# A change to a kernel

A Trainium2 kernel in Tile. Each change is traced through the code before it is run; then its result is given, and at the end why.

## The inputs

From the reference program:

~~~python
D_MODEL = 2048
BATCH = 1
SEQ = 1024
DEPTH = 1
N_META = 16
D_ATTN = D_MODEL // 2
D_LRU = D_MODEL // 2
N_HEADS = 8
HEAD_DIM = D_ATTN // (2 * N_HEADS)
V_DIM = 2 * HEAD_DIM
N_LRU_BLOCKS = 8
LRU_BLOCK = D_LRU // N_LRU_BLOCKS
CONV_WIDTH = 4
LRU_C = 8.0
N_BUCKETS = 32
MAX_DISTANCE = 128
Q_BLOCK = 128
NORM_EPS = 1e-6
SUBLN_EPS = 1e-5
D_IN = 4 * D_ATTN + 2 * D_LRU
NEG_INF = -1e30
kernel_name = "hymba_diffattn_rglru_block"
_first_inputs = setup_inputs
_narrow_inputs = setup_inputs
~~~

The reference program's inputs, by name, type and shape:

~~~text
x: float32 [1, 1024, 2048]
meta_tokens: float32 [16, 2048]
rel_bias: float32 [32, 8]
norm_g: float32 [1, 2048]
w_in: float32 [1, 2048, 6144]
conv_w: float32 [1, 4, 1024]
conv_b: float32 [1, 1024]
w_a: float32 [1, 8, 128, 128]
b_a: float32 [1, 1024]
w_x: float32 [1, 8, 128, 128]
b_x: float32 [1, 1024]
lru_lambda: float32 [1, 1024]
lam_q1: float32 [1, 64]
lam_k1: float32 [1, 64]
lam_q2: float32 [1, 64]
lam_k2: float32 [1, 64]
subln_g: float32 [1, 128]
w_out: float32 [1, 2048, 2048]
final_g: float32 [2048]
~~~

## The kernel

This version passes the check below. Lines that stand in the diff are not repeated here, as marked.

~~~python
import math
from contextlib import ExitStack
import numpy as np
import concourse.bass as bass
import concourse.tile as tile
from concourse import mybir
from concourse.masks import make_identity
F32 = mybir.dt.float32
F32R = mybir.dt.float32r
AF = mybir.ActivationFunctionType
ALU = mybir.AluOpType
AX = mybir.AxisListType
PSUM = bass.MemoryType.PSUM
DRAM = bass.MemoryType.DRAM
P = 128
D = 2048
SEQ = 1024
META = 16
KT = D // P
H = 8
HD = 64
HALF = 512
LA = META + HALF
T_ALL = META + SEQ
NB = 32
VEC = 383
NEG = -1e30
EPS = 1e-6
SUB_EPS = 1e-5
LAM_INIT = 0.8 - 0.6 * math.exp(-0.3 * 0)
M_Q, M_K, M_V, M_GA, M_U, M_GR = 0, 8, 16, 24, 32, 40
def score_chunks(t):
    s = 144 + 128 * t
    if s <= 512:
        return [(0, s)]
    if s <= 656:
        return [(0, s - 256), (s - 256, 256)]
    if s - 512 <= 512:
        return [(0, s - 512), (s - 512, 512)]
    h = (s - 512) // 2
    return [(0, h), (h, h), (s - 512, 512)]
def score_regions(t):
    s = 144 + 128 * t
    near = max(0, s - 256)
    out = []
    for ci, (c0, w) in enumerate(score_chunks(t)):
        regs = []
        if c0 < near:
            regs.append((c0, min(c0 + w, near) - c0, False))
        if c0 + w > near:
            a = max(c0, near)
            regs.append((a, c0 + w - a, True))
        out.append((c0, w, regs))
    return out
class Trunk:
    def __init__(self, tc, aps):
        self.tc = tc
        self.nc = tc.nc
        self.__dict__.update(aps)
    def split(self, hi, lo, src):
# ... lines 61 to 70 stand in the diff
            lo = self.wpool.tile([P, 1024], F32R, tag="wlo", name="wlo", bufs=3)
# ... lines 72 to 114 stand in the diff
        base = LA if B else 0
        nv = 9 if B else 5
        kk = pool.tile([P, 2, nk], F32R, tag="kk", name="kk", bufs=2)
        kl = pool.tile([P, nk], F32R, tag="kl", name="kl", bufs=2)
# ... lines 119 to 183 stand in the diff
        for t in range(t0, t0 + 4):
            s_len = 144 + 128 * t
            qc = slice((t - t0) * P, (t - t0 + 1) * P)
            regs = score_regions(t)
            nr = sum(len(r) for _, _, r in regs)
            st = pool.tile([P, 16], F32, tag="st", name="st", bufs=4)
            mx = st[:, 0:2 * nr].rearrange("p (j r) -> p j r", j=2)
            nm, l, rc = st[:, 10:12], st[:, 12:14], st[:, 14:16]
            s = [pool.tile([P, smax], F32, tag="s0", name="s0", bufs=5),
                 pool.tile([P, smax], F32, tag="s1", name="s1", bufs=2)]
            for j in range(2):
# ... lines 195 to 201 stand in the diff
                                     start=False, stop=True)
                    for a, n, near in rr:
                        if near:
                            o = 256 - (s_len - a)
                            nc.vector.tensor_tensor_reduce(
                                out=s[j][:, a:a + n], in0=ps[:, a - c0:a - c0 + n], in1=toep[:, o:o + n],
                                scale=1.0, scalar=-3.0e38, op0=ALU.add, op1=ALU.max,
                                accum_out=mx[:, j, k:k + 1])
                        else:
                            nc.vector.tensor_scalar(
                                out=s[j][:, a:a + n], in0=ps[:, a - c0:a - c0 + n],
                                scalar1=self.b31[:, h:h + 1], scalar2=-3.0e38, op0=ALU.add, op1=ALU.max,
                                accum_out=mx[:, j, k:k + 1])
                        k += 1
            nc.vector.tensor_reduce(out=nm, in_=mx, axis=AX.X, op=ALU.max, negate=True)
            for j in range(2):
                nc.scalar.activation(s[j][:, :s_len], s[j][:, :s_len], AF.Exp, bias=nm[:, j:j + 1],
                                     accum_out=l[:, j:j + 1])
            nc.vector.reciprocal(out=rc, in_=l)
            nc.vector.tensor_scalar(out=rc[:, 1:2], in0=rc[:, 1:2], scalar1=self.lam[:, 0:1], scalar2=None,
                                    op0=ALU.mult)
            nc.scalar.activation(s[1][:, :s_len], s[1][:, :s_len], AF.Copy, scale=rc[:, 1:2])
# ... lines 224 to 229 stand in the diff
            nt = 4 - f
            c0, n = (0, META) if i == 0 else (META + (i - 1) * P, P)
            ps = self.ps.tile([P, 512], F32, tag="T", name="T", bufs=2)
            for t in range(f, 4):
                nc.tensor.transpose(ps[:n, (t - f) * P:(t - f + 1) * P], probs[t][:, c0:c0 + n], self.ident)
            w = nt * P
            ph = pool.tile([P, 512], F32R, tag="pth", name="pth", bufs=2)
            pl = pool.tile([P, 512], F32R, tag="ptl", name="ptl", bufs=2)
            self.split(ph[:n, :w], pl[:n, :w], ps[:n, :w])
            o = pv[:, f * P:]
# ... lines 240 to 269 stand in the diff
        return hi, lo
    def lru_part(self, b, half, pool, gw, carry):
        nc = self.nc
        n = HALF if half else LA
        par = self.lru_par[:, 8 * b:8 * b + 8]
        state = {}
        def u_sink(c0, w):
            def f(ps):
                if c0 == 0:
                    state["ue"] = ue = pool.tile([P, 3 + LA], F32, tag="ue", name="ue", bufs=1)
                    if half:
# ... lines 281 to 287 stand in the diff
        def finish():
            ue = state["ue"]
            uc = pool.tile([P, LA], F32, tag="uc", name="uc", bufs=1)[:, :n]
            nc.vector.tensor_scalar(out=uc, in0=ue[:, 3:3 + n], scalar1=par[:, 3:4], scalar2=par[:, 4:5],
                                    op0=ALU.mult, op1=ALU.add)
# ... lines 293 to 300 stand in the diff
            gates = []
# ... lines 302 to 308 stand in the diff
                    nc.tensor.matmul(ps[:, :w], lhsT=wh, rhs=ul[:, c], start=False, stop=False)
                    nc.tensor.matmul(ps[:, :w], lhsT=wl, rhs=uh[:, c], start=False, stop=True)
                    nc.scalar.activation(o[:, c], ps[:, :w], AF.Sigmoid, bias=par[:, 5 + g:6 + g])
                gates.append(o)
            r, gi = gates
            th = pool.tile([P, LA], F32, tag="th", name="th", bufs=1)[:, :n]
            nc.scalar.activation(th, r, AF.Tanh, scale=self.negc[:, b:b + 1])
            nc.scalar.activation(r, r, AF.Exp, scale=self.posc[:, b:b + 1])
            d = pool.tile([P, LA], F32, tag="dd", name="dd", bufs=2)[:, :n]
            nc.vector.tensor_scalar(out=d, in0=th, scalar1=1.0, scalar2=None, op0=ALU.add)
            nc.vector.reciprocal(out=d, in_=d)
            nc.vector.scalar_tensor_tensor(out=th, in0=th, scalar=2.0, in1=d, op0=ALU.mult, op1=ALU.mult)
            nc.scalar.activation(th, th, AF.Sqrt)
            if not half:
                nc.vector.memset(th[:, 0:1], 1.0)
            nc.vector.tensor_tensor(out=gi, in0=gi, in1=uc, op=ALU.mult)
            nc.vector.tensor_tensor(out=gi, in0=gi, in1=th, op=ALU.mult)
            nc.vector.tensor_tensor_scan(out=d, data0=r, data1=gi,
                                         initial=carry[:, 3:4] if half else 0.0,
                                         op0=ALU.mult, op1=ALU.add)
            if not half:
                nc.vector.tensor_copy(out=carry[:, 3:4], in_=d[:, n - 1:n])
# ... lines 331 to 338 stand in the diff
            self.emit_mix(pool, half, H + b, sg)
        return u_sink, g_sink
    def lru(self, b, pool, hTs, halves):
        gw = self.lru_weights(b, pool)
        if 0 in halves:
            self.carry[b] = self.const.tile([P, 4], F32, tag=f"carry{b}", name="carry")
        ujobs, gjobs = [], []
# ... lines 346 to 368 stand in the diff
        lq = pool.tile([P, 4, HD], F32, name="lq")
        nc.gpsimd.dma_start(out=lq, in_=self.lam_vecs.partition_broadcast(P))
        pr = pool.tile([P, HD], F32, name="pr")
        ls = pool.tile([P, 2], F32, name="ls")
        for i in range(2):
            nc.vector.tensor_tensor(out=pr, in0=lq[:, 2 * i, :], in1=lq[:, 2 * i + 1, :], op=ALU.mult)
            nc.vector.tensor_reduce(out=ls[:, i:i + 1], in_=pr, axis=AX.X, op=ALU.add)
        nc.scalar.activation(ls, ls, AF.Exp)
        self.lam = c.tile([P, 1], F32, name="lam")
        nc.vector.tensor_scalar(out=self.lam, in0=ls[:, 0:1], scalar1=ls[:, 1:2], scalar2=LAM_INIT,
                                op0=ALU.subtract, op1=ALU.add)
        self.b31 = c.tile([P, H], F32, name="b31")
        nc.gpsimd.dma_start(out=self.b31, in_=self.rel_bias[NB - 1].partition_broadcast(P))
        rb = pool.tile([NB, H], F32, name="rb")
        nc.gpsimd.dma_start(out=rb, in_=self.rel_bias)
        oh = pool.tile([NB + 1, VEC + 1], F32, name="oh")
        nc.gpsimd.dma_start(out=oh, in_=self.onehot)
        for h in range(H):
# ... lines 387 to 395 stand in the diff
        nc.gpsimd.dma_start(out=self.lru_par, in_=self.lru_params)
        lam = pool.tile([P, 8], F32, name="lmb")
        nc.vector.tensor_copy(out=lam, in_=self.lru_par.rearrange("p (b k) -> p b k", k=8)[:, :, 7])
        ab = pool.tile([P, 8], F32, name="lab")
        z = pool.tile([P, 8], F32, name="lz")
        z2 = pool.tile([P, 8], F32, name="lz2")
        acc = pool.tile([P, 8], F32, name="lacc")
        nc.vector.tensor_scalar(out=ab, in0=lam, scalar1=-1.0, scalar2=None, op0=ALU.mult)
        nc.vector.tensor_tensor(out=ab, in0=ab, in1=lam, op=ALU.min)
        nc.scalar.activation(z, ab, AF.Exp)
        nc.vector.tensor_scalar(out=acc, in0=z, scalar1=2.0, scalar2=None, op0=ALU.add)
        nc.vector.reciprocal(out=acc, in_=acc)
        nc.vector.tensor_tensor(out=z, in0=z, in1=acc, op=ALU.mult)
        nc.vector.tensor_tensor(out=z2, in0=z, in1=z, op=ALU.mult)
        nc.vector.memset(acc, 1.0 / 17.0)
        for k in (15, 13, 11, 9, 7, 5, 3, 1):
            nc.vector.tensor_tensor(out=acc, in0=acc, in1=z2, op=ALU.mult)
            nc.vector.tensor_scalar(out=acc, in0=acc, scalar1=1.0 / k, scalar2=None, op0=ALU.add)
        nc.vector.scalar_tensor_tensor(out=acc, in0=acc, scalar=2.0, in1=z, op0=ALU.mult, op1=ALU.mult)
        nc.vector.tensor_scalar(out=lam, in0=lam, scalar1=-1.0, scalar2=0.0, op0=ALU.mult, op1=ALU.max)
        nc.vector.tensor_tensor(out=acc, in0=acc, in1=lam, op=ALU.add)
        self.negc = c.tile([P, 8], F32, name="negc")
        self.posc = c.tile([P, 8], F32, name="posc")
        nc.vector.tensor_scalar(out=self.negc, in0=acc, scalar1=8.0, scalar2=None, op0=ALU.mult)
        nc.vector.tensor_scalar(out=self.posc, in0=acc, scalar1=-8.0, scalar2=None, op0=ALU.mult)
    def out_half(self, half, mix, ypool, g_b):
        nc = self.nc
        ys = []
        for t in range(4):
            y = ypool.tile([P, D], F32, tag="y", name="y", bufs=4)
            r = half * HALF + t * P
            nc.sync.dma_start(out=y, in_=self.x[r:r + P, :])
            ss = ypool.tile([P, 8], F32, tag="ss", name="ss", bufs=4)
            ys.append((y, ss))
# ... lines 430 to 436 stand in the diff
                    for t in range(4):
                        tk = slice(t * P, (t + 1) * P)
                        mh, ml = mix[e][:, 0, tk], mix[e][:, 1, tk]
                        nc.tensor.matmul(acc[t], lhsT=mh, rhs=wh, start=(e == 0), stop=False)
                        nc.tensor.matmul(acc[t], lhsT=mh, rhs=wl, start=False, stop=False)
                        nc.tensor.matmul(acc[t], lhsT=ml, rhs=wh, start=False, stop=(e == 15))
            for t in range(4):
                y, ss = ys[t]
                c = slice(cg * 512, (cg + 1) * 512)
                nc.vector.tensor_tensor(out=y[:, c], in0=acc[t], in1=y[:, c], op=ALU.add)
                j = ypool.tile([P, 512], F32, tag="junk", name="junk", bufs=1)
                nc.scalar.activation(j, y[:, c], AF.Square, accum_out=ss[:, cg:cg + 1])
# ... lines 449 to 460 stand in the diff
        tc, nc = self.tc, self.nc
        top = ExitStack()
        self.carry = {}
        self.const = top.enter_context(tc.tile_pool(name="const", bufs=1, side="left"))
        dram = top.enter_context(tc.tile_pool(name="dscr", bufs=1, space=DRAM))
        self.skew = [dram.tile([P, VEC + 1], F32, name=f"skew{h}") for h in range(H)]
        self.kk_d = [dram.tile([P, 2, LA], F32, name=f"kk_d{h}") for h in range(H)]
        self.kl_d = [dram.tile([P, LA], F32, name=f"kl_d{h}") for h in range(H)]
# ... lines 469 to 522 stand in the diff
                self.head(h, 1, hTB, at)
        right.close()
        ps_cm.__exit__(None, None, None)
        fin = ExitStack()
        self.ps = fin.enter_context(tc.tile_pool(name="pso", bufs=1, space=PSUM, reuse_waits="tile"))
        m1 = fin.enter_context(tc.tile_pool(name="m1", bufs=1, side="right", reuse_waits="tile"))
        yp = fin.enter_context(tc.tile_pool(name="yp", bufs=1, side="left", reuse_waits="tile"))
        m2 = fin.enter_context(tc.tile_pool(name="m2", bufs=1, side="left", reuse_waits="tile"))
        mixes = []
        for half in range(2):
            mix = []
            for e in range(16):
                if half == 1 and e < 12:
                    t = m2.tile([P, 2, HALF], F32R, name=f"mixB{e}")
                else:
                    t = m1.tile([P, 2, HALF], F32R, tag="mix", name="mix", bufs=16)
                nc.sync.dma_start(out=t.bitcast(F32), in_=self.mix_d[half][e])
                mix.append(t)
            mixes.append(mix)
            if half == 0:
                g_b = yp.tile([P, D], F32, name="fg_b")
                nc.sync.dma_start(out=g_b, in_=self.final_g.partition_broadcast(P))
            self.out_half(half, mix, yp, g_b)
        fin.close()
        top.close()
def _onehot():
    d = 255 - np.arange(VEC)
    n = np.maximum(d, 1).astype(np.float32) / np.float32(NB // 2)
    big = NB // 2 + (np.log(n) / np.float32(math.log(P / (NB // 2))) * np.float32(NB // 2)).astype(np.int32)
    bucket = np.where(np.maximum(d, 0) < NB // 2, np.maximum(d, 0), np.minimum(big, NB - 1))
    t = np.zeros((NB + 1, VEC + 1), np.float32)
    ok = d >= 0
    t[bucket[ok], np.arange(VEC)[ok]] = 1.0
    t[NB, :VEC][~ok] = NEG
    return t
def kernel(**inputs):
    import concourse.bacc as bacc
    from concourse.bass_utils import run_bass_kernel_spmd
# ... lines 561 to 572 stand in the diff
        "lru_params": par.reshape(8, 8, P).transpose(2, 1, 0).reshape(P, 64),
        "lam_vecs": np.stack([a["lam_q1"][0], a["lam_k1"][0], a["lam_q2"][0], a["lam_k2"][0]]),
        "subln_g": a["subln_g"][0].reshape(P, 1),
        "final_g": a["final_g"],
        "onehot": _onehot(),
    }
    arrays = {k: np.ascontiguousarray(v) for k, v in arrays.items()}
    nc = bacc.Bacc("TRN2", target_bir_lowering=False, num_devices=1)
# ... lines 581 to 587 stand in the diff
~~~

## The check

Each version is built for the chip and then run in the instruction-level simulator with its race detector on. The run must end, and the outputs must be finite and agree with the reference within bounds. A version can fail by a data race, a semaphore race, a deadlock, NaN or inf, wrong values, a read of memory that it has not written, or a refusal by the build. The simulator fills memory that was never written with NaN and refuses most reads of bytes that still belong to an earlier tile. Tile gives a tile its slot at its first write; tiles of one tag take their slots in the order in which the code first writes them, while other ready work may be reordered; a deadlock over slots is found when the kernel is built.

## Change 1, to the kernel above

~~~diff
--- before.py
+++ after.py
@@ -61,10 +61,20 @@
         nc = self.nc
         nc.scalar.activation(hi, src, AF.Copy)
         nc.vector.tensor_tensor(out=lo, in0=src, in1=hi.bitcast(F32), op=ALU.subtract)
-    def load_w(self, src, n=2):
+    def rsqrt(self, out, r, v, t):
+        nc = self.nc
+        nc.scalar.activation(r, v, AF.Sqrt)
+        nc.vector.reciprocal(out=r, in_=r)
+        nc.vector.tensor_tensor(out=t, in0=r, in1=r, op=ALU.mult)
+        nc.vector.tensor_tensor(out=t, in0=t, in1=v, op=ALU.mult)
+        nc.vector.tensor_scalar(out=t, in0=t, scalar1=-0.5, scalar2=1.5, op0=ALU.mult, op1=ALU.add)
+        nc.vector.tensor_tensor(out=out, in0=r, in1=t, op=ALU.mult)
+    def load_in(self, m, a, b):
+        return self.load_w(lambda i: self.w_in[m, :, i * 1024:(i + 1) * 1024], a, b)
+    def load_w(self, src, a, b):
         nc = self.nc
         out = []
-        for i in range(n):
+        for i in range(a, b):
             raw = self.wpool.tile([P, 1024], F32, tag="wraw", name="wraw", bufs=2)
             nc.sync.dma_start(out=raw, in_=src(i))
             hi = self.wpool.tile([P, 1024], F32R, tag="whi", name="whi", bufs=3)
@@ -72,43 +82,63 @@
             self.split(hi, lo, raw)
             out.append((hi, lo))
         return out
-    def proj(self, m, jobs):
-        nc = self.nc
-        ws = self.load_w(lambda i: self.w_in[m, :, i * 1024:(i + 1) * 1024])
-        for hT, c0, n, sink in jobs:
-            ps = self.ps.tile([P, 512], F32, tag="proj", name="proj", bufs=2)
+    def proj(self, *groups):
+        nc = self.nc
+        work = []
+        for m, jobs in groups:
+            ws = self.load_in(m, 0, 2) if isinstance(m, int) else m
+            if len(groups) == 1:
+                work += [[(ws, j)] for j in jobs]
+            else:
+                work.append([(ws, j) for j in jobs])
+        if len(groups) > 1:
+            work = [sum(work, [])]
+        for unit in work:
+            acc = [self.ps.tile([P, 512], F32, tag=j[3], name="proj", bufs=3 if j[3] == "S" else 2) for _, j in unit]
             for kt in range(KT):
-                hi, lo = ws[kt // 8]
                 c = slice((kt % 8) * P, (kt % 8) * P + P)
-                xh = hT[0][kt // 4][:, kt % 4, c0:c0 + n]
-                xl = hT[1][kt // 4][:, kt % 4, c0:c0 + n]
-                nc.tensor.matmul(ps[:, :n], lhsT=hi[:, c], rhs=xh, start=(kt == 0), stop=False)
-                nc.tensor.matmul(ps[:, :n], lhsT=hi[:, c], rhs=xl, start=False, stop=False)
-                nc.tensor.matmul(ps[:, :n], lhsT=lo[:, c], rhs=xh, start=False, stop=(kt == KT - 1))
-            sink(ps)
-    def prep(self, pool, src, n, g_b, dst, done=None):
-        nc = self.nc
-        x = pool.tile([P, D], F32, tag="px", name="px", bufs=1 if done else 3)
-        nc.sync.dma_start(out=x[:n], in_=src)
-        st = pool.tile([P, 8], F32, tag="pst", name="pst", bufs=2)
-        for i in range(4):
-            junk = self.ps.tile([P, 512], F32, tag="S", name="S", bufs=2)
-            nc.scalar.activation(junk[:n], x[:n, i * 512:(i + 1) * 512], AF.Square, accum_out=st[:n, i:i + 1])
-        nc.vector.tensor_reduce(out=st[:n, 4:5], in_=st[:n, 0:4], axis=AX.X, op=ALU.add)
-        nc.scalar.activation(st[:n, 5:6], st[:n, 4:5], AF.Sqrt, bias=self.eps[:n], scale=1.0 / D)
-        nc.vector.reciprocal(out=st[:n, 6:7], in_=st[:n, 5:6])
-        nc.vector.scalar_tensor_tensor(out=x[:n], in0=x[:n], scalar=st[:n, 6:7], in1=g_b[:n],
-                                       op0=ALU.mult, op1=ALU.mult)
-        for g in range(4):
-            ps = self.ps.tile([P, 4, P], F32, tag="T", name="T", bufs=2)
-            for i in range(4):
-                k = 4 * g + i
-                nc.tensor.transpose(ps[:, i, :n], x[:n, k * P:(k + 1) * P], self.ident[:n, :n])
-            hi, lo = dst(g)
-            self.split(hi, lo, ps[:, :, :n])
-            if done:
-                done(g, hi, lo)
-    def head(self, h, half, hT, pool):
+                for (ws, (hT, c0, n, _, _)), ps in zip(unit, acc):
+                    hi, lo = ws[kt // 8]
+                    xh, xl = hT[0][kt][:, c0:c0 + n], hT[1][kt][:, c0:c0 + n]
+                    nc.tensor.matmul(ps[:, :n], lhsT=hi[:, c], rhs=xh, start=(kt == 0), stop=False)
+                    nc.tensor.matmul(ps[:, :n], lhsT=hi[:, c], rhs=xl, start=False, stop=False)
+                    nc.tensor.matmul(ps[:, :n], lhsT=lo[:, c], rhs=xh, start=False, stop=(kt == KT - 1))
+            for (_, j), ps in zip(unit, acc):
+                j[4](ps)
+    def prep(self, pool, src, n, hT, off, bufs):
+        nc = self.nc
+        acc = self.rstd[:, off:off + n]
+        def step(i):
+            raw = pool.tile([P, 2 * n], F32, tag="xraw", name="xraw", bufs=bufs)
+            nc.sync.dma_start(out=raw, in_=src[i])
+            for k in range(2):
+                kt = 2 * i + k
+                x = raw[:, k * n:(k + 1) * n]
+                g = self.g_col[:, kt:kt + 1]
+                if k:
+                    nc.vector.tensor_scalar(out=hT[0][kt], in0=x, scalar1=g, scalar2=None, op0=ALU.mult)
+                else:
+                    nc.scalar.activation(hT[0][kt], x, AF.Copy, scale=g)
+                nc.vector.scalar_tensor_tensor(out=hT[1][kt], in0=x, scalar=g, in1=hT[0][kt].bitcast(F32),
+                                               op0=ALU.mult, op1=ALU.subtract)
+                if kt == 0:
+                    nc.scalar.activation(acc, x, AF.Square)
+                else:
+                    sq = pool.tile([P, n], F32, tag="sqx", name="sqx", bufs=self.sq_bufs)
+                    nc.scalar.activation(sq[:, :n], x, AF.Square)
+                    nc.gpsimd.tensor_tensor(out=acc, in0=acc, in1=sq[:, :n], op=ALU.add)
+        def finish():
+            h = n // 2
+            for c0 in (0, h):
+                ps = self.ps.tile([P, 512], F32, tag="S", name="S", bufs=3)
+                nc.tensor.matmul(ps[:, :h], lhsT=self.ones.bitcast(F32), rhs=acc[:, c0:c0 + h], start=True, stop=True)
+                vr = pool.tile([P, n], F32, tag="sqx", name="vr", bufs=self.sq_bufs)
+                tt = pool.tile([P, n], F32, tag="sqx", name="tt", bufs=self.sq_bufs)
+                v, r, t = vr[:, :h], vr[:, h:2 * h], tt[:, :h]
+                nc.vector.tensor_scalar(out=v, in0=ps[:, :h], scalar1=EPS, scalar2=None, op0=ALU.add)
+                self.rsqrt(self.rstd[:, off + c0:off + c0 + h], r, v, t)
+        return step, finish
+    def head(self, h, half, hT, pool, first=None):
         nc = self.nc
         B = half == 1
         nk = T_ALL if B else LA
@@ -119,65 +149,57 @@
         vv = pool.tile([P, 2, nv, P], F32R, tag="vv", name="vv", bufs=2)
         vh, vl = vv[:, 0], vv[:, 1]
         toep = pool.tile([P, 256], F32, tag="toep", name="toep", bufs=2)
-        nc.sync.dma_start(out=toep, in_=bass.AP(
+        nc.gpsimd.dma_start(out=toep, in_=bass.AP(
             tensor=self.skew[h].tensor, offset=self.skew[h].offset + 127, ap=[[VEC, P], [1, 256]]))
         if B:
-            nc.sync.dma_start(out=kk[:, :, :LA].bitcast(F32), in_=self.kk_d[h])
-            nc.sync.dma_start(out=kl[:, :LA].bitcast(F32), in_=self.kl_d[h])
-            nc.sync.dma_start(out=vv[:, :, 1:5, :].bitcast(F32), in_=self.v_d[h])
-            nc.sync.dma_start(out=vv[:META, :, 0, :].bitcast(F32), in_=self.vm_d[h])
+            nc.gpsimd.dma_start(out=kk[:, :, :LA].bitcast(F32), in_=self.kk_d[h])
+            nc.gpsimd.dma_start(out=kl[:, :LA].bitcast(F32), in_=self.kl_d[h])
+            nc.gpsimd.dma_start(out=vv[:, :, 1:5, :].bitcast(F32), in_=self.v_d[h])
+            nc.gpsimd.dma_start(out=vv[:META, :, 0, :].bitcast(F32), in_=self.vm_d[h])
         qq = pool.tile([P, 2, HALF], F32R, tag="qq", name="qq", bufs=2)
-        ql = pool.tile([P, HALF], F32R, tag="ql", name="ql", bufs=1)
         q0 = 0 if B else META
+        rs_q = self.rstd[:, META + half * HALF:META + (half + 1) * HALF]
         def q_sink(ps):
+            if first:
+                first[2]()
+            f = pool.tile([P, HALF], F32, tag="qf", name="qf", bufs=2)
+            nc.vector.scalar_tensor_tensor(out=f, in0=ps, scalar=0.125, in1=rs_q, op0=ALU.mult, op1=ALU.mult)
             for j in range(2):
                 r = slice(64 * j, 64 * j + 64)
-                nc.scalar.activation(qq[r, j, :], ps[r, :], AF.Copy, scale=0.125)
-                nc.vector.scalar_tensor_tensor(out=ql[r, :], in0=ps[r, :], scalar=0.125,
-                                               in1=qq[r, j, :].bitcast(F32), op0=ALU.mult, op1=ALU.subtract)
-            nc.gpsimd.dma_start(out=qq[64:128, 0, :], in_=ql[0:64, :])
-            nc.gpsimd.dma_start(out=qq[0:64, 1, :], in_=ql[64:128, :])
+                self.split(qq[r, j, :], f[r, :], f[r, :])
+            nc.gpsimd.dma_start(out=qq[64:128, 0, :], in_=f[0:64, :])
+            nc.gpsimd.dma_start(out=qq[0:64, 1, :], in_=f[64:128, :])
         def k_sink(c0, n):
             def f(ps):
                 c = slice(base + c0, base + c0 + n)
+                kf = pool.tile([P, HALF], F32, tag="qf", name="qf", bufs=2)
+                nc.vector.tensor_tensor(out=kf[:, :n], in0=ps[:, :n], in1=self.rstd[:, c], op=ALU.mult)
                 for j in range(2):
                     r = slice(64 * j, 64 * j + 64)
-                    nc.scalar.activation(kk[r, j, c], ps[r, :n], AF.Copy)
-                    nc.vector.tensor_tensor(out=kl[r, c], in0=ps[r, :n], in1=kk[r, j, c].bitcast(F32),
-                                            op=ALU.subtract)
+                    self.split(kk[r, j, c], kl[r, c], kf[r, :n])
                 nc.gpsimd.dma_start(out=kk[64:128, 0, c], in_=kk[0:64, 0, c])
                 nc.gpsimd.dma_start(out=kk[0:64, 1, c], in_=kk[64:128, 1, c])
             return f
-        vT = pool.tile([P, nk - base], F32, tag="vT", name="vT", bufs=1)
+        vT = pool.tile([P, nk - base], F32, tag="tmp", name="vT", bufs=2)
         def v_sink(c0, n):
             def f(ps):
-                nc.scalar.activation(vT[:, c0:c0 + n], ps[:, :n], AF.Copy)
+                nc.vector.tensor_tensor(out=vT[:, c0:c0 + n], in0=ps[:, :n],
+                                        in1=self.rstd[:, base + c0:base + c0 + n], op=ALU.mult)
             return f
         eg = pool.tile([P, HALF], F32, tag="eg", name="eg", bufs=2)
         gr = pool.tile([P, HALF], F32, tag="gr", name="gr", bufs=2)
         def g_sink(ps):
-            nc.scalar.activation(eg, ps, AF.Exp, scale=-1.0)
-            nc.vector.tensor_copy(out=gr, in_=ps)
+            nc.vector.tensor_tensor(out=gr, in0=ps, in1=rs_q, op=ALU.mult)
+            nc.scalar.activation(eg, gr, AF.Exp, scale=-1.0)
         kc = [(0, 512)] if B else [(0, 272), (272, 256)]
-        self.proj(M_Q + h, [(hT, q0, HALF, q_sink)])
-        self.proj(M_K + h, [(hT, c0, n, k_sink(c0, n)) for c0, n in kc])
-        self.proj(M_V + h, [(hT, c0, n, v_sink(c0, n)) for c0, n in kc])
-        if not B:
-            ps = self.ps.tile([P, 4, P], F32, tag="T", name="T", bufs=2)
-            nc.tensor.transpose(ps[:META, 0, :], vT[:, 0:META], self.ident)
-            self.split(vh[:META, 0, :], vl[:META, 0, :], ps[:META, 0, :])
-        ps = self.ps.tile([P, 4, P], F32, tag="T", name="T", bufs=2)
-        o = 0 if B else META
-        for i in range(4):
-            nc.tensor.transpose(ps[:, i, :], vT[:, o + i * P:o + (i + 1) * P], self.ident)
-        a = 5 if B else 1
-        self.split(vh[:, a:a + 4, :], vl[:, a:a + 4, :], ps)
-        if not B:
-            nc.gpsimd.dma_start(out=self.kk_d[h], in_=kk.bitcast(F32))
-            nc.gpsimd.dma_start(out=self.kl_d[h], in_=kl.bitcast(F32))
-            nc.gpsimd.dma_start(out=self.v_d[h], in_=vv[:, :, 1:5, :].bitcast(F32))
-            nc.gpsimd.dma_start(out=self.vm_d[h], in_=vv[:META, :, 0, :].bitcast(F32))
-        self.proj(M_GA + h, [(hT, q0, HALF, g_sink)])
+        gq = (M_Q + h, [(hT, q0, HALF, "S" if first else "proj", q_sink)])
+        gk = (M_K + h, [(hT, c0, n, "proj", k_sink(c0, n)) for c0, n in kc])
+        if first:
+            self.proj((first[0], gq[1]), (first[1], gk[1]))
+            first[3]()
+        else:
+            self.proj(gq)
+            self.proj(gk)
         t0 = 4 * half
         smax = 144 + 128 * (t0 + 3)
         probs = []
@@ -195,7 +217,7 @@
                 r = slice(64 * j, 64 * j + 64)
                 k = 0
                 for c0, w, rr in regs:
-                    ps = self.ps.tile([P, 512], F32, tag="S", name="S", bufs=2)
+                    ps = self.ps.tile([P, 512], F32, tag="S", name="S", bufs=3)
                     nc.tensor.matmul(ps[:, :w], lhsT=qq[:, j, qc], rhs=kk[:, j, c0:c0 + w],
                                      start=True, stop=False)
                     nc.tensor.matmul(ps[:, :w], lhsT=qq[r, j, qc], rhs=kl[r, c0:c0 + w],
@@ -224,6 +246,23 @@
             nc.vector.scalar_tensor_tensor(out=s[0][:, :s_len], in0=s[0][:, :s_len], scalar=rc[:, 0:1],
                                            in1=s[1][:, :s_len], op0=ALU.mult, op1=ALU.subtract)
             probs.append(s[0])
+        self.proj((M_V + h, [(hT, c0, n, "proj", v_sink(c0, n)) for c0, n in kc]))
+        if not B:
+            ps = self.ps.tile([P, 4, P], F32, tag="T", name="T", bufs=2)
+            nc.tensor.transpose(ps[:META, 0, :], vT[:, 0:META], self.ident)
+            self.split(vh[:META, 0, :], vl[:META, 0, :], ps[:META, 0, :])
+        ps = self.ps.tile([P, 4, P], F32, tag="T", name="T", bufs=2)
+        o = 0 if B else META
+        for i in range(4):
+            nc.tensor.transpose(ps[:, i, :], vT[:, o + i * P:o + (i + 1) * P], self.ident)
+        a = 5 if B else 1
+        self.split(vh[:, a:a + 4, :], vl[:, a:a + 4, :], ps)
+        if not B:
+            nc.gpsimd.dma_start(out=self.kk_d[h], in_=kk.bitcast(F32))
+            nc.gpsimd.dma_start(out=self.kl_d[h], in_=kl.bitcast(F32))
+            nc.gpsimd.dma_start(out=self.v_d[h], in_=vv[:, :, 1:5, :].bitcast(F32))
+            nc.gpsimd.dma_start(out=self.vm_d[h], in_=vv[:META, :, 0, :].bitcast(F32))
+        self.proj((M_GA + h, [(hT, q0, HALF, "proj", g_sink)]))
         pv = self.ps.tile([P, HALF], F32, tag="pv", name="pv", bufs=1)
         for i in range(nv):
             f = max(0, (i - 1) - t0) if i else 0
@@ -240,30 +279,32 @@
             nc.tensor.matmul(o, lhsT=vh[:n, i, :], rhs=ph[:n, :w], start=(i == 0), stop=False)
             nc.tensor.matmul(o, lhsT=vh[:n, i, :], rhs=pl[:n, :w], start=False, stop=False)
             nc.tensor.matmul(o, lhsT=vl[:n, i, :], rhs=ph[:n, :w], start=False, stop=(i == nv - 1))
-        att = pool.tile([P, HALF], F32, tag="att", name="att", bufs=1)
-        sq = pool.tile([P, HALF], F32, tag="sq", name="sq", bufs=1)
+        att = pool.tile([P, HALF], F32, tag="tmp", name="att", bufs=2)
+        sq = pool.tile([P, HALF], F32, tag="tmp", name="sq", bufs=2)
         sqh = pool.tile([P, HALF], F32R, tag="pth", name="pth", bufs=2)
         sql = pool.tile([P, HALF], F32R, tag="ptl", name="ptl", bufs=2)
         nc.scalar.activation(att, pv, AF.Copy)
         nc.vector.tensor_tensor(out=sq, in0=att, in1=att, op=ALU.mult)
         self.split(sqh, sql, sq)
-        ms = self.ps.tile([P, HALF], F32, tag="ms", name="ms", bufs=1)
+        ms = self.ps.tile([P, HALF], F32, tag="pv", name="ms", bufs=1)
         nc.tensor.matmul(ms, lhsT=self.ones, rhs=sqh, start=True, stop=False)
         nc.tensor.matmul(ms, lhsT=self.ones, rhs=sql, start=False, stop=True)
-        nc.scalar.activation(sq, ms, AF.Sqrt, bias=self.sub_eps)
+        nc.scalar.activation(sq, ms, AF.Sqrt, bias=self.sub_eps, scale=D / P)
         nc.vector.scalar_tensor_tensor(out=eg, in0=eg, scalar=1.0, in1=sq, op0=ALU.add, op1=ALU.mult)
         nc.vector.reciprocal(out=eg, in_=eg)
         nc.vector.scalar_tensor_tensor(out=gr, in0=att, scalar=self.sub_g, in1=gr, op0=ALU.mult, op1=ALU.mult)
         nc.vector.tensor_tensor(out=gr, in0=gr, in1=eg, op=ALU.mult)
         self.emit_mix(pool, half, h, gr)
     def emit_mix(self, pool, half, e, src):
-        mx = pool.tile([P, 2, HALF], F32R, tag="mx", name="mx", bufs=1)
-        self.split(mx[:, 0, :], mx[:, 1, :], src)
-        self.nc.gpsimd.dma_start(out=self.mix_d[half][e], in_=mx.bitcast(F32))
+        hi = pool.tile([P, HALF], F32R, tag="pth", name="mxh", bufs=2)
+        lo = pool.tile([P, HALF], F32R, tag="ptl", name="mxl", bufs=2)
+        self.split(hi, lo, src)
+        self.nc.gpsimd.dma_start(out=self.mix_d[half][e][:, 0], in_=hi.bitcast(F32))
+        self.nc.gpsimd.dma_start(out=self.mix_d[half][e][:, 1], in_=lo.bitcast(F32))
     def lru_weights(self, b, pool):
         nc = self.nc
         raw = pool.tile([P, 256], F32, tag="lw", name="lw", bufs=1)
-        nc.sync.dma_start(out=raw, in_=self.w_gate[b])
+        nc.gpsimd.dma_start(out=raw, in_=self.w_gate[b])
         hi = pool.tile([P, 256], F32R, tag="lwh", name="lwh", bufs=2)
         lo = pool.tile([P, 256], F32R, tag="lwl", name="lwl", bufs=2)
         self.split(hi, lo, raw)
@@ -281,7 +322,8 @@
                         nc.vector.tensor_copy(out=ue[:, 0:3], in_=carry[:, 0:3])
                     else:
                         nc.vector.memset(ue[:, 0:3], 0.0)
-                nc.scalar.activation(state["ue"][:, 3 + c0:3 + c0 + w], ps[:, :w], AF.Copy)
+                nc.vector.tensor_tensor(out=state["ue"][:, 3 + c0:3 + c0 + w], in0=ps[:, :w],
+                                        in1=self.rstd[:, half * LA + c0:half * LA + c0 + w], op=ALU.mult)
                 if c0 + w == n:
                     state["h"] = finish()
             return f
@@ -293,8 +335,8 @@
             for i in range(3):
                 nc.vector.scalar_tensor_tensor(out=uc, in0=ue[:, i:i + n], scalar=par[:, i:i + 1], in1=uc,
                                                op0=ALU.mult, op1=ALU.add)
-            uh = pool.tile([P, LA], F32R, tag="uh", name="uh", bufs=1)[:, :n]
-            ul = pool.tile([P, LA], F32R, tag="ul", name="ul", bufs=1)[:, :n]
+            uh = pool.tile([P, LA], F32R, tag="pth", name="uh", bufs=2)[:, :n]
+            ul = pool.tile([P, LA], F32R, tag="ptl", name="ul", bufs=2)[:, :n]
             self.split(uh, ul, uc)
             if not half:
                 nc.vector.tensor_copy(out=carry[:, 0:3], in_=ue[:, n:n + 3])
@@ -302,7 +344,7 @@
             for g in range(2):
                 o = pool.tile([P, LA], F32, tag=f"gate{g}", name="gate", bufs=1)[:, :n]
                 for c0, w in ([(0, 512)] if half else [(0, 272), (272, 256)]):
-                    ps = self.ps.tile([P, 512], F32, tag="S", name="S", bufs=2)
+                    ps = self.ps.tile([P, 512], F32, tag="S", name="S", bufs=3)
                     c = slice(c0, c0 + w)
                     wh, wl = gw[0][:, g * P:(g + 1) * P], gw[1][:, g * P:(g + 1) * P]
                     nc.tensor.matmul(ps[:, :w], lhsT=wh, rhs=uh[:, c], start=True, stop=False)
@@ -331,8 +373,11 @@
             return d
         def g_sink(ps):
             sg = pool.tile([P, HALF], F32, tag="sg", name="sg", bufs=1)
-            nc.scalar.activation(sg, ps, AF.Sigmoid)
-            nc.vector.tensor_tensor(out=sg, in0=ps, in1=sg, op=ALU.mult)
+            gx = pool.tile([P, HALF], F32, tag="gx", name="gx", bufs=1)
+            nc.vector.tensor_tensor(out=gx, in0=ps, in1=self.rstd[:, META + half * HALF:META + (half + 1) * HALF],
+                                    op=ALU.mult)
+            nc.scalar.activation(sg, gx, AF.Sigmoid)
+            nc.vector.tensor_tensor(out=sg, in0=gx, in1=sg, op=ALU.mult)
             hst = state["h"]
             o = 0 if half else META
             nc.vector.tensor_tensor(out=sg, in0=sg, in1=hst[:, o:o + HALF], op=ALU.mult)
@@ -346,23 +391,24 @@
         for half in halves:
             us, gs = self.lru_part(b, half, pool, gw, self.carry[b])
             if half:
-                ujobs.append((hTs[1], 0, HALF, us(0, HALF)))
-                gjobs.append((hTs[1], 0, HALF, gs))
+                ujobs.append((hTs[1], 0, HALF, "proj", us(0, HALF)))
+                gjobs.append((hTs[1], 0, HALF, "proj", gs))
             else:
-                ujobs += [(hTs[0], c0, w, us(c0, w)) for c0, w in [(0, 272), (272, 256)]]
-                gjobs.append((hTs[0], META, HALF, gs))
+                ujobs += [(hTs[0], c0, w, "proj", us(c0, w)) for c0, w in [(0, 272), (272, 256)]]
+                gjobs.append((hTs[0], META, HALF, "proj", gs))
         return ujobs, gjobs
-    def setup(self, pool):
+    def setup0(self):
         nc = self.nc
         c = self.const
         self.ident = c.tile([P, P], F32, name="ident")
         make_identity(nc, self.ident)
-        self.eps = c.tile([P, 1], F32, name="eps")
-        nc.vector.memset(self.eps, EPS)
         self.sub_eps = c.tile([P, 1], F32, name="sub_eps")
         nc.vector.memset(self.sub_eps, SUB_EPS)
         self.ones = c.tile([P, P], F32R, name="ones")
-        nc.vector.memset(self.ones.bitcast(F32), 1.0 / P)
+        nc.vector.memset(self.ones.bitcast(F32), 1.0 / D)
+    def setup(self, pool):
+        nc = self.nc
+        c = self.const
         self.sub_g = c.tile([P, 1], F32, name="sub_g")
         nc.gpsimd.dma_start(out=self.sub_g, in_=self.subln_g)
         nc.vector.tensor_scalar(out=self.sub_g, in0=self.sub_g, scalar1=1.0 - LAM_INIT, scalar2=None, op0=ALU.mult)
@@ -387,9 +433,9 @@
             lh = pool.tile([NB + 1, P], F32, tag="lh", name="lh", bufs=2)
             nc.vector.memset(lh[NB:NB + 1, :], 1.0)
             nc.vector.tensor_copy(out=lh[:NB, :], in_=rb[:, h:h + 1].to_broadcast([NB, P]))
-            ps = self.ps.tile([P, 512], F32, tag="S", name="S", bufs=2)
+            ps = self.ps.tile([P, 512], F32, tag="S", name="S", bufs=3)
             nc.tensor.matmul(ps[:, :VEC + 1], lhsT=lh, rhs=oh, start=True, stop=True)
-            vt = pool.tile([P, VEC + 1], F32, tag="vt", name="vt", bufs=2)
+            vt = pool.tile([P, VEC + 1], F32, tag="vt", name="vt", bufs=1)
             nc.vector.tensor_copy(out=vt, in_=ps[:, :VEC + 1])
             nc.gpsimd.dma_start(out=self.skew[h], in_=vt)
         self.lru_par = c.tile([P, 64], F32, name="lru_par_sb")
@@ -430,7 +476,7 @@
         for cg in range(4):
             acc = [self.ps.tile([P, 512], F32, tag="o", name="o", bufs=8) for _ in range(4)]
             for ep in range(8):
-                (hi, lo), = self.load_w(lambda i: self.w_out[cg, ep], 1)
+                (hi, lo), = self.load_w(lambda i: self.w_out[cg, ep], 0, 1)
                 for i in range(2):
                     e = 2 * ep + i
                     wh, wl = hi[:, i * 512:(i + 1) * 512], lo[:, i * 512:(i + 1) * 512]
@@ -449,12 +495,13 @@
         for t in range(4):
             y, ss = ys[t]
             nc.vector.tensor_reduce(out=ss[:, 4:5], in_=ss[:, 0:4], axis=AX.X, op=ALU.add)
-            nc.scalar.activation(ss[:, 5:6], ss[:, 4:5], AF.Sqrt, bias=self.eps, scale=1.0 / D)
-            nc.vector.reciprocal(out=ss[:, 5:6], in_=ss[:, 5:6])
+            nc.vector.tensor_scalar(out=ss[:, 4:5], in0=ss[:, 4:5], scalar1=1.0 / D, scalar2=EPS,
+                                    op0=ALU.mult, op1=ALU.add)
+            self.rsqrt(ss[:, 6:7], ss[:, 5:6], ss[:, 4:5], ss[:, 7:8])
             r = half * HALF + t * P
             for q in range(2):
                 c = slice(q * 1024, (q + 1) * 1024)
-                nc.vector.scalar_tensor_tensor(out=y[:, c], in0=y[:, c], scalar=ss[:, 5:6], in1=g_b[:, c],
+                nc.vector.scalar_tensor_tensor(out=y[:, c], in0=y[:, c], scalar=ss[:, 6:7], in1=g_b[:, c],
                                                op0=ALU.mult, op1=ALU.mult)
                 nc.sync.dma_start(out=self.out[r:r + P, c], in_=y[:, c])
     def build(self):
@@ -469,54 +516,53 @@
         self.v_d = [dram.tile([P, 2, 4, P], F32, name=f"v_d{h}") for h in range(H)]
         self.vm_d = [dram.tile([META, 2, P], F32, name=f"vm_d{h}") for h in range(H)]
         self.mix_d = [[dram.tile([P, 2, HALF], F32, name=f"mix_d{x}_{e}") for e in range(16)] for x in range(2)]
-        hT_d = [[dram.tile([P, 4, HALF], F32, name=f"hT_d{i}_{g}") for g in range(4)] for i in range(2)]
         self.wpool = top.enter_context(tc.tile_pool(name="wpool", bufs=1, side="left"))
         self.ps = tc.tile_pool(name="ps", bufs=1, space=PSUM)
         ps_cm = self.ps
         self.ps = ps_cm.__enter__()
         left = ExitStack()
         hA = left.enter_context(tc.tile_pool(name="hA", bufs=1, side="left"))
-        hTA = [[hA.tile([P, 4, LA], F32R, name=f"hTA{i}_{g}") for g in range(4)] for i in range(2)]
-        with tc.tile_pool(name="prepA", bufs=1, side="right") as pool:
-            g_b = pool.tile([P, D], F32, name="g_b")
-            nc.gpsimd.dma_start(out=g_b, in_=self.norm_g.partition_broadcast(P))
-            self.eps = self.const.tile([P, 1], F32, name="eps0")
-            nc.vector.memset(self.eps, EPS)
-            self.setup(pool)
-            c0 = 0
-            for src, n in [(self.meta, META)] + [(self.x[t * P:(t + 1) * P, :], P) for t in range(4)]:
-                self.prep(pool, src, n, g_b,
-                          lambda g, c0=c0, n=n: (hTA[0][g][:, :, c0:c0 + n], hTA[1][g][:, :, c0:c0 + n]))
-                c0 += n
+        hTA = [[hA.tile([P, LA], F32R, name=f"hTA{i}_{k}") for k in range(KT)] for i in range(2)]
+        self.rstd = self.const.tile([P, T_ALL], F32, name="rstd")
+        self.g_col = self.const.tile([P, KT], F32, name="g_col")
+        nc.sync.dma_start(out=self.g_col, in_=self.norm_g)
         with ExitStack() as s:
-            at = s.enter_context(tc.tile_pool(name="attA", bufs=1, side="right", reuse_waits="tile"))
-            pb = s.enter_context(tc.tile_pool(name="prepB", bufs=1, side="right", reuse_waits="tile"))
-            g_b = pb.tile([P, D], F32, name="g_b2")
-            nc.gpsimd.dma_start(out=g_b, in_=self.norm_g.partition_broadcast(P))
+            pa = s.enter_context(tc.tile_pool(name="prepA", bufs=1, side="right"))
+            at = s.enter_context(tc.tile_pool(name="attA", bufs=1, side="right"))
+            self.setup0()
+            self.sq_bufs = 4
+            step, fin_a = self.prep(pa, self.xa, LA, hTA, 0, 3)
+            wq, wk = [], []
+            for i in range(8):
+                step(i)
+                if i == 0:
+                    wq += self.load_in(M_Q, 0, 1)
+                    wk += self.load_in(M_K, 0, 1)
+                if i == 2:
+                    wq += self.load_in(M_Q, 1, 2)
+                    wk += self.load_in(M_K, 1, 2)
+            first = (wq, wk, fin_a, lambda: self.setup(pa))
             for h in range(H):
-                self.head(h, 0, (hTA[0], hTA[1]), at)
-                if h >= 2 and h < 6:
-                    t = h - 2
-                    def dst(g):
-                        return (pb.tile([P, 4, P], F32R, tag="sh", name="sh", bufs=2),
-                                pb.tile([P, 4, P], F32R, tag="sl", name="sl", bufs=2))
-                    def done(g, hi, lo, t=t):
-                        for i, v in enumerate((hi, lo)):
-                            nc.gpsimd.dma_start(out=hT_d[i][g][:, :, t * P:(t + 1) * P], in_=v.bitcast(F32))
-                    self.prep(pb, self.x[HALF + t * P:HALF + (t + 1) * P, :], P, g_b, dst, done)
+                self.head(h, 0, hTA, at, first if h == 0 else None)
         right = ExitStack()
         hB = right.enter_context(tc.tile_pool(name="hB", bufs=1, side="right", reuse_waits="tile"))
-        hTB = [[None] * 4, [None] * 4]
-        for g in range(4):
-            for i in range(2):
-                hTB[i][g] = hB.tile([P, 4, HALF], F32R, name=f"hTB{i}_{g}")
-                nc.sync.dma_start(out=hTB[i][g].bitcast(F32), in_=hT_d[i][g])
-        with tc.tile_pool(name="lru", bufs=1, side="left", reuse_waits="tile") as pool:
-            for b in range(8):
-                for halves in ((0, 1),):
-                    uj, gj = self.lru(b, pool, (hTA, hTB), halves)
-                    self.proj(M_U + b, uj)
-                    self.proj(M_GR + b, gj)
+        hTB = [[hB.tile([P, HALF], F32R, name=f"hTB{i}_{k}") for k in range(KT)] for i in range(2)]
+        with ExitStack() as s:
+            pool = s.enter_context(tc.tile_pool(name="lru", bufs=1, side="left", reuse_waits="tile"))
+            pb = s.enter_context(tc.tile_pool(name="prepB", bufs=1, side="left", reuse_waits="tile"))
+            self.sq_bufs = 2
+            step, fin_b = self.prep(pb, self.xb, HALF, hTB, LA, 1)
+            order = [(0, (0,)), (1, (0,)), (0, (1,)), (1, (1,))] + [(b, (0, 1)) for b in range(2, 8)]
+            todo = list(range(8))
+            for b, halves in order:
+                uj, gj = self.lru(b, pool, (hTA, hTB), halves)
+                if (b, halves) == (0, (1,)):
+                    j = uj[0]
+                    uj = [j[:4] + (lambda ps, f=j[4]: (fin_b(), f(ps)),)]
+                for m, jobs in ((M_U, uj), (M_GR, gj)):
+                    self.proj((m + b, jobs))
+                    for _ in range(min(len(todo), 4) if b or m == M_GR else 0):
+                        step(todo.pop(0))
         left.close()
         with tc.tile_pool(name="attB", bufs=1, side="left", reuse_waits="tile") as at:
             for h in range(H):
@@ -561,12 +607,14 @@
     a = {k: np.asarray(v) for k, v in inputs.items()}
     w_in = a["w_in"][0].reshape(KT, P, 48, P).transpose(2, 1, 0, 3).reshape(48, P, KT * P)
     w_out = a["w_out"][0].reshape(8, 2, P, 4, 512).transpose(3, 0, 2, 1, 4).reshape(4, 8, P, 1024)
+    xt = np.concatenate([a["meta_tokens"], a["x"][0]], axis=0).T.reshape(KT, P, T_ALL)
     par = np.concatenate([a["conv_w"][0], a["conv_b"], a["b_a"], a["b_x"], a["lru_lambda"]], axis=0)
     arrays = {
         "x": a["x"][0],
-        "meta": a["meta_tokens"],
         "rel_bias": a["rel_bias"],
-        "norm_g": a["norm_g"][0],
+        "xa": xt[:, :, :LA].reshape(8, 2, P, LA).transpose(0, 2, 1, 3).reshape(8, P, 2 * LA),
+        "xb": xt[:, :, LA:].reshape(8, 2, P, HALF).transpose(0, 2, 1, 3).reshape(8, P, 2 * HALF),
+        "norm_g": a["norm_g"][0].reshape(KT, P).T,
         "w_in": w_in,
         "w_out": w_out,
         "w_gate": np.stack([a["w_a"][0], a["w_x"][0]], axis=2).reshape(8, P, 2 * P),
@@ -581,7 +629,7 @@
     aps = {k: nc.dram_tensor(k, v.shape, mybir.dt.from_np(v.dtype), kind="ExternalInput").ap()
            for k, v in arrays.items()}
     aps["out"] = nc.dram_tensor("out", (SEQ, D), F32, kind="ExternalOutput").ap()
-    with tile.TileContext(nc) as tc:
+    with tile.TileContext(nc, schedule_with_timeline_sim=True) as tc:
         Trunk(tc, aps).build()
     r = run_bass_kernel_spmd(nc, [arrays], core_ids=[0])
     return r.results[0]["out"].reshape(1, SEQ, D)
~~~

### Trace

1. The diff in order:
- `rsqrt` and `load_in`: new helpers; `load_w(src, a, b)` has new arguments, over tags wraw 2, whi 3, wlo 3.
- `proj(*groups)`: job tuples gain a PSUM tag, and several groups can share one kt loop.
- `prep`: returns `step` and `finish`; tags xraw, sqx; writes `hT`, `self.rstd`.
- `head`: toep and cached K/V loads move to gpsimd; `ql` becomes `f`/`kf` (tag qf); scores now come before V and gate; `first[3]()` is called after Q/K.
- Attention tail: att, sq and vT share tag tmp; ms shares pv; mx splits into pth/ptl.
- lru: rstd multiplies, tag sharing, `gx`.
- `setup` splits into `setup0` and `setup`; S goes to 3 bufs, vt to 1.
- `out_half`: `rsqrt`. `build`: new pools, step schedule, order of lru passes. Host arrays: xa, xb, `norm_g`.

2. PSUM banks. proj 2 + S 3 + T 2 + pv 1 = 8, exactly the eight banks. `ms` takes pv's only slot: its first write follows `nc.scalar.activation(att, pv, AF.Copy)`, the last read of pv. The next head's pv then follows the Sqrt read of ms. That closes.

3. Do four weight tiles in three whi slots block? The order is wq0, wk0, wq1, wk1. wk1 needs wq0's slot, released after the kt=7 Q matmul. The shared loop reaches `ws[kt // 8]` index 1 only at kt=8, so kt 0..7 need only wq0 and wk0. Those matmuls need hT 0..7, from steps 0..3. Step 3 stands after wk1's load in the code, but uses another tag, and ready work may pass the unready split. No cycle appears. The unit's PSUM is Q in S (1 of 3) and two K chunks in proj (2 of 2).

4. Statistics. kt=0 writes `acc` by Square; kt 1..15 add on gpsimd, all in SBUF, which is legal. `finish` for A runs c0=0 and 264 with h=264; the first pass overwrites columns 0..263 and the second reads 264..527, untouched. v and r fill `vr` up to 2h=528=n. With ones = 1/D the product is the mean square. For B, h=256 and sqx has 2 slots; each trip takes two tiles, released before the next trip needs them. `scale=D / P` = 16 turns 1/2048 into 1/128 for the sub-norm. Correct.

5. SBUF sums, against about 208 KiB.
- Const: about 5740. wpool: 8192+12288+12288 = 32768.
- Phase A: hTA 67584, prepA 12672+8448+about 5576 = 26696, attA 72896. Total 205684.
- lru phase: hTA 67584, hTB 65536, lru 32460, prepB 4096+4096 = 8192, with const and wpool: 212280, so about 550 left. Rounding small tiles to 32 bytes adds about 232. It still fits, narrowly.
- attB: 107584 + 65536 + 38508 = 211628. It fits.

6. Q split in place: `self.split(qq[r, j, :], f[r, :], f[r, :])`. The Copy reads f, then the subtraction overwrites f with the low part. Then `nc.gpsimd.dma_start(out=qq[64:128, 0, :], in_=f[0:64, :])` goes from F32 to F32R. Is a casting DMA legal here? The Trainium skill's DMA page allows a cast only on the software path, and says a float32r destination always casts; gpsimd is that path. Closed.

7. New names and moved reads. `self.ident`, `self.ones`, `self.sub_eps` come from `setup0`, before prep. `self.rstd` for A is finished inside `q_sink` through `first[2]()`, ahead of the K sinks. Now `setup`, which writes `b31`, `lam`, `sub_g`, `lru_par`, negc, posc and the skew tiles, is no longer run before the heads. It is `first[3]`, called in head 0 after `self.proj((first[0], gq[1]), (first[1], gk[1]))`. `b31` is read in the score loop, after that. `lam` too. `sub_g` comes later still.

8. What of skew? Its writer is `nc.gpsimd.dma_start(out=self.skew[h], in_=vt)`, in `setup`'s loop over h. Its reader is near the top of `head`: `nc.gpsimd.dma_start(out=toep, in_=bass.AP(tensor=self.skew[h].tensor, ...))`. Trip h=0: head starts, the toep tile is made, and the load reads skew[0], offset 127, pitch 383, 128 rows of 256. Only then come the Q and K sinks, the shared proj, and `first[3]()`. Does anything else write skew[0] earlier? `build` only creates `self.skew` with `dram.tile`; no printed line before head 0 fills it. The lines left out in `setup` are the few near its start, and the skew write is visible in its loop.

9. Could the dependency tracking turn the order round? In code order the read precedes the write, so the tracked hazard is write-after-read: the write must follow the read. Nothing makes the toep load wait for a write that is traced later. Both are on gpsimd, also with the load first. For h=1..7 the head runs after `setup`, so skew[h] is written; only head 0 of half 0 is affected. Head 0 of half 1 reads skew[0] again, long after it is filled.

10. Consequence: toep for head 0 takes 128×256 values of a DRAM tile with no writer before it. The near regions then use `in1=toep[:, o:o + n]` in every query tile of head 0, so anything read there goes into the scores, the softmax, the mix and the output. The memory is never written, so the simulator holds NaN there.

11. The remaining lru order: pass (0,(0,)) gives 4 steps after M_GR; pass (1,(0,)) gives 4 after M_U, so `todo` is empty after eight steps. Pass (0,(1,)) first reads hTB and runs `fin_b` before its u sink; pass (1,(1,)) then reads a finished rstd. carry[0] and carry[1] come from their half-0 passes. uh, ul and the mix tiles share pth/ptl with two slots: the gate matmuls release uh before the second mix needs it. Host layout: xa is (8, P, 2·528), matching `raw[:, k * n:(k + 1) * n]` with kt = 2i+k. All consistent.

12. Weighing: the tight space sums and the shared weight slots close. The read of skew[0] ahead of its only writer is certain on every schedule. The forecast is that the check stops on this read of unwritten memory; if the read itself were let through, NaN would follow in the output, and a refusal while the tile is placed is a smaller possibility.

Verdict before the run: it reads memory that it has not written, or goes out of bounds (chance of passing: 4 in 100).

### Result

The version produced NaN or inf.

~~~text
NonfiniteError: skew0_60 has 32768 nan elements, 100%
~~~

## Trying a fix

Steps 8 to 10 found it: `skew0_60` is `self.skew[0]`, and 32768 is the 128 by 256 elements of head 0's `toep` load, traced ahead of `setup`. The load has to follow `first[3]()`; its first consumer, the score loop, stands later still.

~~~diff
--- before.py
+++ after.py
@@ -149,7 +149,4 @@
         vv = pool.tile([P, 2, nv, P], F32R, tag="vv", name="vv", bufs=2)
         vh, vl = vv[:, 0], vv[:, 1]
-        toep = pool.tile([P, 256], F32, tag="toep", name="toep", bufs=2)
-        nc.gpsimd.dma_start(out=toep, in_=bass.AP(
-            tensor=self.skew[h].tensor, offset=self.skew[h].offset + 127, ap=[[VEC, P], [1, 256]]))
         if B:
             nc.gpsimd.dma_start(out=kk[:, :, :LA].bitcast(F32), in_=self.kk_d[h])
@@ -201,4 +198,7 @@
             self.proj(gq)
             self.proj(gk)
+        toep = pool.tile([P, 256], F32, tag="toep", name="toep", bufs=2)
+        nc.gpsimd.dma_start(out=toep, in_=bass.AP(
+            tensor=self.skew[h].tensor, offset=self.skew[h].offset + 127, ap=[[VEC, P], [1, 256]]))
         t0 = 4 * half
         smax = 144 + 128 * (t0 + 3)
~~~

In head 0 of half 0 the load now follows `setup`, so a read-after-write dependency on `skew[0]` holds it; the other heads keep written sources. The same tile moves within one pool, with the same two slots, so no space total changes. Its last address, 127 + 127 * 383 + 255 = 49023, lies below 128 * 384 = 49152. The remaining risk is a later fault that the NaN stop hid, in the new lru order or the shared tags. Chance of passing: 87 in 100.

The patched version passed the check.

The run confirms that the patched version passes in the simulator; it was not run on a chip. The patch cures the fault: the load now reads what `setup` wrote. It places the `toep` load behind the Q and K copies in the code of every head, though only head 0 of half 0 needed the move. The rest of the change stays, and the printed code shows no other place to mend.

## Why change 1 failed

The deciding rule, from the code and Tile's dependency tracking, is that a read waits only for writes traced earlier; a write traced after it is tracked as write-after-read and held back instead. In the kernel before the change, `self.setup(pool)` in the prepA block ran before the head loop.

A chip would be harmed too (not run). Head 0's half-0 near scores would take whatever that DRAM held as bias, since nothing makes the load wait for the skew write.

The trace in hindsight. Steps 8 and 9 decided it, and they hold on the lack of a writer before head 0's load and on the tracked order.

Step 8 is false in "The lines left out in `setup` are the few near its start": lines 346 to 368 and 387 to 395 stand in the diff, so no line of `setup` is left out. The finding does not depend on it. Step 12 and the verdict named the right read but put it in another class: they forecast a stop for a read of unwritten memory, with NaN in the output only if that read were let through, while the check reported NaN, and on the scratch tile itself.

The result shows that the build accepted the kernel, which settles step 12's doubt about a refusal and the narrow space sum of step 5 (212280 of about 212,800 bytes, recounted). The risks weighed in steps 3 and 11 are settled for the simulator by the patched version, which passed.

To carry over. When a change moves a setup call into a callback inside the first loop trip, list every buffer that setup writes, DRAM scratch included, and check that each read of them, in that trip or before it, is traced after the write it needs.
